# A change to a kernel

A Trainium2 kernel in raw Bass. Each change is traced through the code before it is run; then its result is given, and at the end why.

## The inputs

From the reference program:

~~~python
D_MODEL = 1024
BATCH = 1
SEQ = 512
DEPTH = 2
N_A_LAYERS = DEPTH // 2
N_B_LAYERS = DEPTH - N_A_LAYERS
GDN_HEADS = 8
GDN_DK = 128
GDN_DV = 128
D_QK = GDN_HEADS * GDN_DK
D_VA = GDN_HEADS * GDN_DV
GDN_CONV_CH = 2 * D_QK + D_VA
GDN_IN = 2 * D_QK + 2 * D_VA + 2 * GDN_HEADS
CONV_WIDTH = 4
CHUNK = 64
MLA_HEADS = 8
Q_LORA = 512
KV_LORA = 256
D_NOPE = 128
D_ROPE = 64
D_V = 128
ROPE_THETA = 10000.0
Q_BLOCK = 128
N_EXPERTS = 64
TOP_K = 8
N_GROUPS = 8
TOPK_GROUPS = 4
D_EXPERT = 256
D_SHARED = 256
ROUTED_SCALE = 2.5
EXPERT_BLOCK = 128
DN_ALPHA = (2 * DEPTH) ** 0.25
DN_BETA = (8 * DEPTH) ** -0.25
EPS = 1e-6
LN_EPS = 1e-5
F32 = jnp.float32
kernel_name = 'yoco_gdn_mla_moe_deepnorm'
~~~

The reference program's inputs, by name, type and shape:

~~~text
x: float32 [1, 512, 1024]
a_w_in: float32 [1, 1024, 4112]
a_conv_w: float32 [1, 4, 3072]
a_A_log: float32 [1, 8]
a_dt_bias: float32 [1, 8]
a_onorm_w: float32 [1, 128]
a_w_out: float32 [1, 1024, 1024]
b_w_dq: float32 [1, 1024, 512]
b_qnorm_w: float32 [1, 512]
b_w_uq: float32 [1, 512, 1536]
b_w_o: float32 [1, 1024, 1024]
kv_w_dkv: float32 [1024, 320]
kv_norm_w: float32 [256]
kv_w_ukv: float32 [256, 2048]
ln1_g: float32 [2, 1024]
ln1_b: float32 [2, 1024]
ln2_g: float32 [2, 1024]
ln2_b: float32 [2, 1024]
moe_w_router: float32 [2, 1024, 64]
moe_router_bias: float32 [2, 64]
moe_w_gate: float32 [2, 64, 1024, 256]
moe_w_up: float32 [2, 64, 1024, 256]
moe_w_down: float32 [2, 64, 256, 1024]
moe_ws_gate: float32 [2, 1024, 256]
moe_ws_up: float32 [2, 1024, 256]
moe_ws_down: float32 [2, 256, 1024]
~~~

## The kernel

This version passes the check below. Parts that the changes do not touch are left out, as marked.

~~~python
from contextlib import ExitStack
import numpy as np
import concourse.bass as bass
from concourse import mybir
F32 = mybir.dt.float32
F32R = mybir.dt.float32r
U32 = mybir.dt.uint32
I32 = mybir.dt.int32
ALU = mybir.AluOpType
ACT = mybir.ActivationFunctionType
AX = mybir.AxisListType
P = 128
T = 512
TT = T // P
D = 1024
KD = D // P
H = 8
HG = 4
CHUNK = 64
CONV = 4
N_QKV = 3 * H
Q_LORA = 512
KQ = Q_LORA // P
KV_LORA = 256
KC = KV_LORA // P
D_ROPE = 64
RH = D_ROPE // 2
QH = P + D_ROPE
E = 64
GROUPS = 8
PER = E // GROUPS
TOP_GROUPS = 4
FE = 256
RING = 6
SLOTS_IN_RING = 12
EXPERT_SLOTS = ((0, 1, 2), (6, 7, 8), (3, 4, 5), (9, 10, 11))
UNIT = 2048
# ... lines 38 to 78 left out
        self.sem, self.base = sem, 0
def build(nc, a, out):
    ctx = ExitStack()
    with ctx:
        def sb(name, shape, dt=F32, scope=ctx):
            return scope.enter_context(nc.sbuf_tensor(name, shape, dt))
        def sem(name):
            return Count(ctx.enter_context(nc.semaphore(name)))
        def sb_both(name, shape, scope=ctx):
            with nc.sbuf_tensor(name + "_r", shape, F32R) as as_f32r:
                pass
            return sb(name, shape, scope=scope), as_f32r
        bank = [ctx.enter_context(nc.psum_tensor(f"bank{i}", [P, 512], F32)) for i in range(8)]
# ... lines 92 to 95 left out
        ring, ring_r = sb_both("ring", [P, SLOTS_IN_RING, UNIT])
        hT = ring[:, 8:10, :].rearrange("p a (k t) -> p (a k) t", t=T)
        resid = ring[:, 10:12, :].rearrange("p a (b d) -> p (a b) d", d=D)
        eps_col = sb("eps_col", [P, 2])
# ... lines 100 to 104 left out
        def heads(ap):
            return ap.rearrange("p (h q) -> p h q", q=P)
        def after(c, n):
            later = Count(c.sem)
            later.base = c.base + n
            return later
# ... lines 111 to 121 left out
        qkv_w_hi = sem("qkv_w_hi")
        qkv_w_lo = sem("qkv_w_lo")
# ... lines 124 to 134 left out
        ukv_ready = sem("ukv_ready")
        uq_ready = sem("uq_ready")
# ... lines 137 to 195 left out
        UNIT_UKV = len(units)
        for j in range(2):
            add_unit(rows_kp(a["kv_w_ukv"], 1024 * j, 1024), 1024, ukv_ready, 8 * (j + 1), next_slot())
        UNIT_UQ = len(units)
# ... lines 200 to 202 left out
        def slot_of(n):
            return place[n][0]
# ... lines 205 to 209 left out
        def loaded(n):
            slot, turn_no, _ = place[n]
            done = sum(1 for m in in_slot[slot][:turn_no] if not isinstance(m, tuple))
            return slot_loaded[slot].sem, LOADED * (done + 1)
        def unit_cols(n):
            width = units[n][1]
            k = units[n][0].shape[1]
            return ring[:, slot_of(n), 0:k * width].rearrange("p (k c) -> p k c", c=width)
# ... lines 218 to 236 left out
        def unit_wait(eng, n):
            eng.wait_ge(*loaded(n))
# ... lines 239 to 350 left out
        z_used = sem("z_used")
# ... lines 352 to 369 left out
        def z_cols(n):
            half, k = divmod(n, KD)
            slot = slot_of(12 + 2 * half)
# ... lines 373 to 397 left out
        def dve_z_lo(v, n):
            v.wait_ge(qkv_w_hi.sem, qkv_w_hi.base + 2 * N_QKV + n + 1)
            high, low = z_parts(n)
            nc.vector.tensor_tensor(two_halves(low), z_cols(n), two_halves(high).bitcast(F32), ALU.subtract).then_inc(qkv_w_lo.sem, 1)
        with nc.Block(name="gdn_projections") as block:
# ... lines 403 to 410 left out
            def _(act):
# ... lines 412 to 415 left out
                for n in range(2 * TT):
                    tt, half = divmod(n, 2)
                    act.wait_ge(tr_ready.sem, tr_ready.base + n + 1)
                    k, tok = slice(4 * half, 4 * half + 4), slice(tt * P, (tt + 1) * P)
# ... lines 420 to 466 left out
            def _(pe):
# ... lines 468 to 509 left out
                for n in range(2 * KD):
                    half, k = divmod(n, KD)
                    pe.wait_ge(qkv_w_lo.sem, qkv_w_lo.base + 2 * N_QKV + n + 1)
                    for tt in range(TT):
# ... lines 514 to 520 left out
                        out, tok = z_bank(half, tt)[:, :], slice(tt * P, (tt + 1) * P)
                        wh, wl = z_parts(n)
# ... lines 523 to 538 left out
            def _(v):
                for n in range(2 * TT):
                    tt, half = divmod(n, 2)
                    v.wait_ge(hT_hi.sem, hT_hi.base + n + 1)
                    k, tok = slice(4 * half, 4 * half + 4), slice(tt * P, (tt + 1) * P)
# ... lines 544 to 606 left out
        core = ExitStack()
# ... lines 608 to 613 left out
        attnT, S = ([pair(f"{n}{b}_") for b in range(2)] for n in ("attnT", "S"))
# ... lines 615 to 661 left out
        with nc.Block(name="gdn_delta_rule") as block:
# ... lines 663 to 681 left out
            def _(pe):
# ... lines 683 to 693 left out
                def gate_rows(s):
                    tt, g, tok, b = tile(s)
# ... lines 696 to 698 left out
                def keys_queries(s, half):
                    tt, g, tok, b = tile(s)
# ... lines 701 to 710 left out
                def gain_rows(s):
                    tt, g, tok, b = tile(s)
# ... lines 713 to 718 left out
                def keys_T(s):
                    tt, g, tok, b = tile(s)
# ... lines 721 to 723 left out
                def product(s, level):
                    tt, g, tok, b = tile(s)
# ... lines 726 to 732 left out
                def transpose_X(s, level):
                    tt, g, tok, b = tile(s)
# ... lines 735 to 737 left out
                def inverse(s, level):
                    tt, g, tok, b = tile(s)
# ... lines 740 to 750 left out
                def values_keys(s):
                    tt, g, tok, b = tile(s)
# ... lines 753 to 759 left out
                def from_state(s, c):
                    tt, g, tok, b = tile(s)
# ... lines 762 to 778 left out
                def from_values(s, c):
                    tt, g, tok, b = tile(s)
# ... lines 781 to 818 left out
            def _(act):
                def decay(s):
                    tt, g, tok, b = tile(s)
# ... lines 822 to 835 left out
                for kind, (rows, b) in enumerate(((row_parts, bank[2]), (row_parts2, bank[6]))):
                    act.wait_ge(row_made.sem, row_made.base + kind + 1)
                    nc.scalar.copy(rows, heads(b[0:H, :])).then_inc(row_copied.sem, 1)
                for s in both(0):
                    decay(s)
                for tt in range(TT):
                    for level in range(LV):
                        for s in both(tt):
                            _, g, _, b = tile(s)
                            act.wait_ge(prod_ready.sem, prod_ready.base + lev(s, level, LV) + 1)
                            nc.scalar.copy(prod_vnew[g][:, :, :], heads(b[1][:, :])).then_inc(prod_copied.sem, 1)
                            if level > 0:
                                act.wait_ge(y_ready.sem, y_ready.base + lev(s, level - 1, LV - 1) + 1)
                                nc.scalar.copy(Y[g][:, :, :], heads(b[2][:, :])).then_inc(y_copied.sem, 1)
# ... lines 850 to 852 left out
                        elif level == 2:
                            act.wait_ge(rms_in.sem, rms_in.base + TT - 1)
                            nc.scalar.activation(o_rms[:, 0:TT - 1, :], o_rms[:, 0:TT - 1, :], ACT.Sqrt, bias=eps_col[:, 0:1]).then_inc(rms_out.sem, 1)
                        elif level > 2 and tt == TT - 1:
                            open_gate(level - 3)
                    for s in both(tt):
# ... lines 859 to 861 left out
                        nc.scalar.copy(v_tok[:, tt, HG * g:HG * g + HG, :], heads(b[1][:, :])).then_inc(uw_copied.sem, 1)
                    for c in range(2):
# ... lines 864 to 866 left out
                        for s in both(tt):
                            _, g, _, b = tile(s)
                            act.wait_ge(scan_ready.sem, scan_ready.base + ev(s, c) + 1)
                            nc.scalar.copy(v_tok[R, tt, HG * g:HG * g + HG, :], heads(b[3][R, :])).then_inc(o_copied.sem, 1)
            @block.vector
            def _(v):
                def decay_arg(s):
                    tt, g, tok, b = tile(s)
# ... lines 875 to 878 left out
                    nc.vector.tensor_tensor(sym[g], upper[g] if tt > 0 else heads(b[0][:, :]), per_head(gcol[:, tt, HG * g:HG * g + HG]), ALU.subtract).then_inc(arg_done.sem, 1)
                def decayed(s, half):
                    tt, g, tok, b = tile(s)
# ... lines 882 to 888 left out
                def weighted(s):
                    tt, g, tok, b = tile(s)
# ... lines 891 to 896 left out
                    nc.vector.tensor_tensor(sym[g], sym[g], per_head(k_gain[:, tt, HG * g:HG * g + HG]), ALU.mult).then_inc(w_scaled.sem, 1)
                def first_X(s):
                    tt, g, tok, b = tile(s)
# ... lines 900 to 905 left out
                def first_Y(s):
                    tt, g, tok, b = tile(s)
                    link(v, "dve", nc.vector.tensor_tensor(Y[g][:, :, :], sym[g], planes(C_MT), ALU.mult))
                    nc.vector.tensor_tensor(Y[g][:, :, :], diag[g], Y[g][:, :, :], ALU.subtract).then_inc(xy_done.sem, 1)
                def scale_keys(s):
                    tt, g, tok, b = tile(s)
# ... lines 912 to 915 left out
                    nc.vector.tensor_tensor(keg_wT[g][:, :, :], heads(b[0][:, :]), per_head(ecol[:, 0, tt, hs]), ALU.mult).then_inc(k_scaled.sem, 1)
# ... lines 917 to 936 left out
                for tt in range(TT):
                    for level in range(LV):
                        for s in both(tt):
                            _, g, _, b = tile(s)
                            v.wait_ge(xy_ready.sem, xy_ready.base + lev(s, level, LV) + 1)
                            if level < LV - 1:
                                nc.vector.tensor_tensor(X[g][:, :, :], X[g][:, :, :], heads(b[3][:, :]), ALU.subtract).then_inc(xy_done.sem, 1)
                            else:
                                nc.vector.tensor_tensor(Y[g][:, :, :], Y[g][:, :, :], heads(b[2][:, :]), ALU.subtract).then_inc(xy_done.sem, 1)
# ... lines 946 to 967 left out
                    for c in range(2):
                        R = slice(c * CHUNK, (c + 1) * CHUNK)
                        for s in both(tt):
                            _, g, _, b = tile(s)
                            v.wait_ge(ws_ready.sem, ws_ready.base + ev(s, c) + 1)
                            nc.vector.tensor_tensor(prod_vnew[g][R, :, :], v_tok[R, tt, HG * g:HG * g + HG, :], heads(b[0][R, :]), ALU.subtract).then_inc(vnew_done.sem, 1)
                        if tt + 1 < TT:
                            first_X(2 * tt + 2 + c)
                        for s in both(tt) if (tt, c) != (TT - 1, 1) else ():
# ... lines 977 to 979 left out
                            nc.vector.tensor_tensor(state[g][:, :, :], sdec[g], heads(b[1][:, :]), ALU.add).then_inc(state_done.sem, 1)
# ... lines 981 to 986 left out
            def _(pool):
                def mask(s, level):
                    tt, g, tok, b = tile(s)
# ... lines 990 to 996 left out
                def diagonal(s):
                    tt, g, tok, b = tile(s)
                    if tt > 0:
                        pool.wait_ge(w_scaled.sem, w_scaled.base + s + 1)
                    nc.gpsimd.tensor_tensor(diag[g], planes(C_ID), per_head(k_gain[:, tt, HG * g:HG * g + HG]), ALU.mult).then_inc(diag_done.sem, 1)
                def upper_part(s):
                    tt, g, tok, b = tile(s)
# ... lines 1004 to 1007 left out
                def scale_values(s):
                    tt, g, tok, b = tile(s)
                    hs = slice(HG * g, HG * g + HG)
                    nc.gpsimd.tensor_tensor(v_tok[:, tt, hs, :], v_tok[:, tt, hs, :], per_head(k_norm[:, tt, hs]), ALU.mult).then_inc(v_scaled.sem, 1)
                def decay_queries(s):
                    tt, g, tok, b = tile(s)
                    hs = slice(HG * g, HG * g + HG)
                    nc.gpsimd.tensor_tensor(qkT[:, hs, tok], qkT[:, hs, tok], eg_row[g][:, :, :], ALU.mult).then_inc(q_decayed.sem, 1)
# ... lines 1016 to 1025 left out
                for tt in range(TT):
# ... lines 1027 to 1042 left out
                    for c in range(2):
                        for s in both(tt) if (tt, c) != (TT - 1, 1) else ():
# ... lines 1045 to 1047 left out
                            nc.gpsimd.tensor_tensor(sdec[g], state[g][:, :, :], eg_last[:, tt % 2, g, :, c:c + 1].to_broadcast([P, HG, P]), ALU.mult).then_inc(state_decayed.sem, 1)
# ... lines 1049 to 1057 left out
        (hT_ready, hT_copied, scores_done, sel_done, count_ready, count_done, xg_cleared, silu2_done, hm_done,
         hmT_ready, hmT_copied, w_done, w_stored, token_done, token_T, lists_done,
         slots_ready, index_done, list_copied, out_list_done, xgT_ready, xgT_hi, hmT_hi, xgT_copied, slot_w_done, y_done, scattered, pool_tick, bias_in,
         gathered0, gathered1, sum_stored0, sum_stored1) = m_.values()
        gathered, sum_stored = (gathered0, gathered1), (sum_stored0, sum_stored1)
        mixed_added = sem("mixed_added")
        def mixer_out(name, layer, mix_h, mix_l, w_hi):
# ... lines 1065 to 1067 left out
            stats = sb(f"ln1_stats_{layer}", [P, TT, 16], scope=ln)
            u0 = UNIT_OUT[layer]
            gated = layer == 0
            def w_cols(n):
                half, k = divmod(n, KD)
                slot = slot_of(u0 + 2 * half)
                return ring[:, slot:slot + 2, k * 256:(k + 1) * 256]
            def w_low(n):
                half, k = divmod(n, KD)
                slot = slot_of(u0 + 2 * half)
                return ring_r[:, slot:slot + 2, k * 256:(k + 1) * 256]
# ... lines 1079 to 1081 left out
            def act_w_hi(act, first, last):
                for n in range(first, last):
                    half, k = divmod(n, KD)
                    if k == 0:
                        unit_wait(act, u0 + 2 * half)
                        unit_wait(act, u0 + 2 * half + 1)
                    nc.scalar.copy(w_high(n).rearrange("p (u c) -> p u c", u=2), w_cols(n)).then_inc(w_hi_done.sem, 1)
            def w_lo(v, n):
                v.wait_ge(w_hi_done.sem, w_hi_done.base + n + 1)
                nc.vector.tensor_tensor(w_low(n), w_cols(n), w_high(n).rearrange("p (u c) -> p u c", u=2).bitcast(F32), ALU.subtract).then_inc(w_lo_done.sem, 1)
            with nc.Block(name=name) as block:
# ... lines 1093 to 1099 left out
                def _(pe):
                    if gated:
                        pe_gated(pe, 0)
                    for n in range(2 * TT):
# ... lines 1104 to 1108 left out
                        out, tok = bank[4 + n % 2][:, :], slice(tt * P, (tt + 1) * P)
                        for k in range(KD):
# ... lines 1111 to 1113 left out
                            wh, wl = w_high(m), w_low(m)
                            nc.tensor.matmul(out, lhsT=mix_l[:, k, tok], rhs=wh, start=k == 0, stop=False)
                            nc.tensor.matmul(out, lhsT=mix_h[:, k, tok], rhs=wl, start=False, stop=False)
                            last = nc.tensor.matmul(out, lhsT=mix_h[:, k, tok], rhs=wh, start=False, stop=k == KD - 1)
# ... lines 1118 to 1123 left out
                        elif tt >= 1:
# ... lines 1125 to 1129 left out
                def _(v):
# ... lines 1131 to 1135 left out
                    for tt in range(TT):
# ... lines 1137 to 1144 left out
                        dve_layer_norm(v, tt, stats, gain, bias)
                        if gated and tt == 0:
                            dve_last_squares(v)
                        elif gated and tt == 1:
                            v.wait_ge(rms_out.sem, rms_out.base + 2)
                            dve_rms_gain(v, slice(TT - 1, TT))
# ... lines 1151 to 1153 left out
                def _(act):
# ... lines 1155 to 1158 left out
                    for tt in range(TT):
                        if tt >= 1:
                            act_layer_norm(act, tt - 1, stats)
                        if gated and tt == 1:
                            act.wait_ge(rms_in.sem, rms_in.base + TT)
                            nc.scalar.activation(o_rms[:, TT - 1, :], o_rms[:, TT - 1, :], ACT.Sqrt, bias=eps_col[:, 0:1]).then_inc(rms_out.sem, 1)
                        if gated and tt + 1 < TT:
                            act_gated_hi(act, tt + 1)
                        if tt >= 1:
                            act_rows(act, tt - 1)
# ... lines 1169 to 1176 stand in the diff
            mixed_added.base += 2 * TT
            hT_ready.base += 2 * TT
            hT_copied.base += 2 * TT
            w_hi_done.base += 2 * KD
# ... lines 1181 to 1184 left out
        small_in.base = SMALL_0
# ... lines 1186 to 1191 left out
        w_hi_done = sem("w_hi_done")
        w_lo_done = sem("w_lo_done")
        def dve_last_squares(v):
            o, sq = v_tok[:, TT - 1, :, :], heads(o_sq[:, :])
# ... lines 1196 to 1207 left out
        def act_gated_hi(act, tt):
            if tt == 0:
                act.wait_ge(onorm_in.sem, onorm_in.base + 16)
            for half in range(2):
                n = 2 * tt + half
                act.wait_ge(tr_ready.sem, tr_ready.base + n + 1)
                nc.scalar.activation(gated_h[:, half * 4:half * 4 + 4, tt * P:(tt + 1) * P], heads(bank[n % 2][:, :]), ACT.Copy, scale=onorm[:, 0:1]).then_inc(gated_hi.sem, 1)
        def dve_gated_lo(v, tt):
            for half in range(2):
                n = 2 * tt + half
                v.wait_ge(gated_hi.sem, gated_hi.base + n + 1)
                k, tok = slice(half * 4, half * 4 + 4), slice(tt * P, (tt + 1) * P)
                nc.vector.scalar_tensor_tensor(out=gated_l[:, k, tok], in0=heads(bank[n % 2][:, :]), scalar=onorm[:, 0:1], in1=gated_h[:, k, tok].bitcast(F32), op0=ALU.mult, op1=ALU.subtract).then_inc(tr_copied.sem, 1)
# ... lines 1221 to 1226 left out
        def moe(layer):
# ... lines 1228 to 1231 left out
            stats = sb(f"ln2_stats_{layer}", [P, TT, 16], scope=ln)
# ... lines 1233 to 1250 left out
            remaining = sb(f"remaining_{layer}", [P, 2, T // 2], scope=mo)
# ... lines 1252 to 1276 left out
            def item_units(r, i, shared):
# ... lines 1278 to 1281 left out
                return slot_of(n0), slot_of(n0 + 2), arrived
            def gate_up_cols(slot, c0, width):
                j, c0 = divmod(c0, HALF)
                return ring[:, slot + j, :].rearrange("p (g c) -> p g c", g=2)[:, :, c0:c0 + width]
# ... lines 1286 to 1298 left out
            def pe_slots(pe, lists_wait, done):
                lists_wait(pe)
                for h in range(2):
                    last = nc.tensor.matmul(bank[5][:, T // 2:T // 2 + E], lhsT=spread[:, :, :].rearrange("p s h -> p (s h)"), rhs=const[:, C_ID, h * E:(h + 1) * E], start=h == 0, stop=h == 1)
# ... lines 1303 to 1313 left out
            def pe_gate_up(pe, r, i, shared=False, halfway=lambda: None):
# ... lines 1315 to 1325 left out
                for k in range(KD):
# ... lines 1327 to 1331 left out
                    else:
# ... lines 1333 to 1335 left out
                        wh, wl = gu_h[:, c, :, part * FE:(part + 1) * FE], gu_l[:, c, :, part * FE:(part + 1) * FE]
                        nc.tensor.matmul(out, lhsT=xl, rhs=wh, start=k == 0, stop=False)
                        nc.tensor.matmul(out, lhsT=xh, rhs=wl, start=False, stop=False)
                        last = nc.tensor.matmul(out, lhsT=xh, rhs=wh, start=False, stop=k == KD - 1)
# ... lines 1340 to 1382 left out
            def act_rows_T(act, r, i):
                for half in range(2):
# ... lines 1385 to 1387 left out
                    nc.scalar.copy(xgT_h[:, r % 2, 4 * half:4 * half + 4, :], heads(bank[2 + half][:, :])).then_inc(xgT_hi.sem, 1)
            def act_gu_hi(act, r, i, parts):
                gate_slot, _, arrived = item_units(r, i, False)
                for c in parts:
# ... lines 1392 to 1395 left out
                    nc.scalar.copy(gu_h[:, c, :, :], gate_up_cols(gate_slot, c * CH // 2, CH // 2)).then_inc(gu_hi.sem, 1)
            def act_down_hi(act, r, i, shared=False):
# ... lines 1398 to 1401 left out
                nc.scalar.copy(down_h[:, :], ring[:, down_slot, 0:CH]).then_inc(down_hi.sem, 1)
# ... lines 1403 to 1408 left out
            def act_hm_T(act, r, i, shared=False):
# ... lines 1410 to 1414 left out
                nc.scalar.copy(hmT_f[:, m % 2, :], bank[4][:, P:2 * P]).then_inc(hmT_hi.sem, 1)
# ... lines 1416 to 1465 left out
            def dve_index(v, done):
                nc.vector.tensor_scalar(index_all[:, :], bank[5][:, T // 2:T // 2 + E], -1.0, float(T), ALU.mult, ALU.add).then_inc(done.sem, 1)
# ... lines 1468 to 1474 left out
            def dve_rows_T(v, r, i):
                for half in range(2):
                    v.wait_ge(xgT_hi.sem, xgT_hi.base + 2 * r + 1 + half + 8 * i)
                    k = slice(4 * half, 4 * half + 4)
                    nc.vector.tensor_tensor(xgT_l[:, r % 2, k, :], heads(bank[2 + half][:, :]), xgT_h[:, r % 2, k, :].bitcast(F32), ALU.subtract).then_inc(xgT_copied.sem, 1)
            def dve_hm_T(v, r, i, shared=False):
                m = r if shared else TT + r
                v.wait_ge(hmT_hi.sem, hmT_hi.base + m + 1 + 4 * i)
                nc.vector.tensor_tensor(hmT_l[:, m % 2, :], bank[4][:, 0:P], hmT_h[:, m % 2, :].bitcast(F32), ALU.subtract).then_inc(hmT_copied.sem, 1)
            def dve_gu_lo(v, r, i, parts):
                gate_slot, _, _ = item_units(r, i, False)
                for c in parts:
                    v.wait_ge(gu_hi.sem, gu_hi.base + CH_GU * r + c + 1 + 4 * CH_GU * i)
                    nc.vector.tensor_tensor(gu_l[:, c, :, :], gate_up_cols(gate_slot, c * CH // 2, CH // 2), gu_h[:, c, :, :].bitcast(F32), ALU.subtract).then_inc(gu_lo.sem, 1)
            def dve_down_lo(v, r, i, shared=False):
# ... lines 1490 to 1492 left out
                nc.vector.tensor_tensor(down_l[:, :], ring[:, down_slot, 0:CH], down_h[:, :].bitcast(F32), ALU.subtract).then_inc(down_lo.sem, 1)
# ... lines 1494 to 1520 left out
            def dve_route(v, while_tokens_turn):
# ... lines 1522 to 1542 left out
                low = const[:, C_LOW, 0:GROUPS * GROUPS].unsqueeze(1).to_broadcast([P, TT, GROUPS * GROUPS])
# ... lines 1544 to 1590 left out
            def pool_gather(pool, r, i):
# ... lines 1592 to 1598 left out
                def move(n):
                    pool.indirect_dma_start(out=middle_rows(xg[r % 2], n), out_offset=None, in_=h_rows, in_offset=bass.IndirectOffsetOnAxis(ap=list_idx[0:n, r % 4:r % 4 + 1], axis=0),
                                                   bounds_check=T - 1, oob_is_err=False).then_inc(gathered[r % 2].sem, 16)
                pool_rows(pool, r, i, move)
            def pool_scatter(pool, r, i):
# ... lines 1604 to 1615 left out
                def move(n):
                    pool.indirect_dma_start(out=moe_sum, out_offset=bass.IndirectOffsetOnAxis(ap=out_idx[0:n, r % 2:r % 2 + 1], axis=0), in_=middle_rows(y[r % 2], n), in_offset=None,
                                                   bounds_check=T - 1, oob_is_err=False, compute_op=ALU.add).then_inc(scattered.sem, 16)
# ... lines 1619 to 1654 left out
            def sp_over(sp):
                weights = [a[w][layer].rearrange("e (p k) c -> e p (k c)", p=P) for w in ("moe_w_gate", "moe_w_up", "moe_w_down")]
                def expert(n, e):
                    sp.wait_ge(ov["free"].sem, ov["free"].base + n + 1 + e)
                    for j, slot in enumerate(OVER_SLOTS):
                        sp.dma_start(ring[:, slot, :], weights[j][bass.ds(e, 1), :, :].rearrange("e p c -> (e p) c")).then_inc(ov["weights"].sem, 16)
# ... lines 1661 to 1702 left out
            def act_over(act):
                def expert(n, e):
                    act.wait_ge(ov["rowsT"].sem, ov["rowsT"].base + n + 1 + e)
                    nc.scalar.copy(hT[:, 0:4, 0:P], heads(bank[2][:, :]))
                    nc.scalar.copy(hT[:, 4:8, 0:P], heads(bank[3][:, :])).then_inc(ov["rowsT_copied"].sem, 1)
# ... lines 1708 to 1710 left out
                    nc.scalar.copy(hT[:, 0:2, P:2 * P], heads(bank[4][:, 0:2 * P])).then_inc(ov["hmT_copied"].sem, 1)
# ... lines 1712 to 1716 left out
            def pool_over(pool):
                pool.sem_inc(ov["free"].sem, 1)
                def expert(n, e):
# ... lines 1720 to 1722 left out
                    pool.indirect_dma_start(out=xg[0][:, :], out_offset=None, in_=h_rows, in_offset=bass.IndirectOffsetOnAxis(ap=list_idx[:, 0:1], axis=0),
                                                   bounds_check=T - 1, oob_is_err=False).then_inc(ov["gathered"].sem, 16)
                    pool.wait_ge(ov["result"].sem, ov["result"].base + n + 1 + e)
                    bump(pool)
                    pool.indirect_dma_start(out=moe_sum, out_offset=bass.IndirectOffsetOnAxis(ap=list_idx[:, 0:1], axis=0), in_=y[0][:, :], in_offset=None,
                                                   bounds_check=T - 1, oob_is_err=False, compute_op=ALU.add).then_inc(ov["added"].sem, 16)
# ... lines 1729 to 1740 left out
            def act_normalise(act, tt):
# ... lines 1742 to 1744 left out
                nc.scalar.activation(r, r, ACT.Identity, bias=stats[:, tt, 15:16], scale=stats[:, tt, 14:15]).then_inc(ln_done.sem, 1)
# ... lines 1746 to 1764 left out
            with nc.Block(name=f"moe{layer}") as block:
                @block.sync
                def _(sp):
# ... lines 1768 to 1773 left out
                    def load_unit(r, i, j):
# ... lines 1775 to 1778 left out
                        for h in range(2):
                            w, c0 = (weights[h], j * HALF) if j < 2 else (weights[2], h * HALF)
                            sp.dma_start(ring[:, slot_of(n), h * HALF:(h + 1) * HALF], w[bass.ds(r + 4 * i, 1), :, c0:c0 + HALF].rearrange("e p c -> (e p) c")).then_inc(slot_loaded[slot_of(n)].sem, 16)
# ... lines 1782 to 1839 left out
                def _(act):
                    act.wait_ge(router_ready.sem, router_ready.base + 1)
                    nc.scalar.activation(scores[:, :, :], bank[2][:, 0:TT * E].rearrange("p (t e) -> p t e", e=E), ACT.Sigmoid).then_inc(scores_done.sem, 1)
# ... lines 1843 to 1865 left out
                    for tt in range(TT):
# ... lines 1867 to 1870 left out
                        else:
                            act_layer_norm(act, tt, stats)
# ... lines 1873 to 1875 left out
                def _(v):
# ... lines 1877 to 1879 left out
                    own(nc.vector.tensor_copy(remaining[:, 0, :], bank[5][:, 0:T // 2]))
# ... lines 1881 to 1914 left out
                    for tt in range(TT):
# ... lines 1916 to 1920 left out
                        else:
                            dve_layer_norm(v, tt, stats, gain, bias)
# ... lines 1923 to 1965 left out
        kT, kT_r = sb_both("kT", [P, H, T], scope=att)
        k_ropeT = sb("k_ropeT", [P, T], scope=att)
        v_all = ring[:, 6:8, :].rearrange("p a (b d) -> p (a b) d", d=D)
        qT, qT_r = sb_both("qT", [P, H, T], scope=att)
        q_ropeT = sb("q_ropeT", [P, H // 2, T], scope=att)
        mla = ExitStack()
        q_norm_w = sb("q_norm_w", [P, Q_LORA], scope=mla)
        ckv = sb("ckv", [P, TT, KV_LORA + D_ROPE], scope=mla)
        k_rope2 = sb("k_rope2", [P, TT, 2, D_ROPE], scope=mla)
# ... lines 1975 to 1982 stand in the diff
        cq_copied = sem("cq_copied")
        ms_done = sem("ms_done")
        root_done = sem("root_done")
        kv_normed = sem("kv_normed")
        q_normed = sem("q_normed")
        low_ready = sem("low_ready")
        low_copied = sem("low_copied")
        ukv_copied = sem("ukv_copied")
        uq_copied = sem("uq_copied")
# ... lines 1992 to 1997 stand in the diff
                pe.wait_ge(rotT_copied.sem, rotT_copied.base + j - 1)
            for tt in range(TT):
                last = nc.tensor.transpose(bank[6 + j % 2][:, tt * P:(tt + 1) * P], rot[:, tt, :, :].rearrange("p a d -> p (a d)"), ident)
            last.then_inc(rotT_ready.sem, 1)
        def copy_rotated(act, j):
            act.wait_ge(rotT_ready.sem, rotT_ready.base + j + 1)
            nc.scalar.copy(q_ropeT[:, j, :], bank[6 + j % 2][:, :]).then_inc(rotT_copied.sem, 1)
        with nc.Block(name="mla_projections") as block:
# ... lines 2006 to 2011 left out
            def _(pe):
                for j in range(2):
                    unit_wait(pe, UNIT_DKV + j)
                w_dkv = ring[:, slot_of(UNIT_DKV):slot_of(UNIT_DKV) + 2, 0:KD * DKV].rearrange("p j (k c) -> p k j c", c=DKV)
# ... lines 2016 to 2021 left out
                for n in range(2 * TT):
                    u, tt = divmod(n, TT)
                    if tt == 0:
                        unit_wait(pe, UNIT_DQ + u)
# ... lines 2026 to 2029 left out
                    w = unit_cols(UNIT_DQ + u)
# ... lines 2031 to 2033 left out
                for tt in range(TT):
                    pe.wait_ge(kv_normed.sem, kv_normed.base + tt + 1)
                    if tt >= 2:
                        pe.wait_ge(low_copied.sem, low_copied.base + tt - 1)
                    for j in range(KC):
                        nc.tensor.transpose(bank[tt % 2][:, j * P:(j + 1) * P], ckv[:, tt, j * P:(j + 1) * P], ident)
# ... lines 2040 to 2060 stand in the diff
                    pe.wait_ge(low_copied.sem, low_copied.base + TT + tt - 1)
                    for j in range(KQ):
                        last = nc.tensor.transpose(bank[tt % 2][:, j * P:(j + 1) * P], cq[:, tt, j * P:(j + 1) * P], ident)
                    last.then_inc(low_ready.sem, 1)
                pe.wait_ge(low_copied.sem, low_copied.base + 2 * TT)
                for j in range(4):
                    unit_wait(pe, UNIT_UQ + j)
                    w = unit_cols(UNIT_UQ + j)
                    for m in range(3):
                        n = 3 * j + m
                        if n < 2:
                            pe.wait_ge(ukv_copied.sem, ukv_copied.base + 15 + n)
                        else:
# ... lines 2074 to 2081 stand in the diff
                                    turn = w[:, k, :].rearrange("p (h c) -> p h c", c=QH)[:, :, P:QH]
                                    last = nc.tensor.matmul(b[:, tt * P:(tt + 1) * P], lhsT=cqT[:, k, tt * P:(tt + 1) * P], rhs=turn, start=k == 0, stop=k == KQ - 1)
                        last.then_inc(uq_ready.sem, 1)
                    if j >= 1:
                        rotated_T(pe, j - 1)
                rotated_T(pe, 3)
            @block.scalar
            def _(act):
                for tt in range(TT):
                    act.wait_ge(ckv_ready.sem, ckv_ready.base + tt + 1)
                    nc.scalar.copy(ckv[:, tt, :], bank[4 + tt % 2][:, 0:KV_LORA + D_ROPE]).then_inc(ckv_copied.sem, 1)
                for n in range(2 * TT):
                    u, tt = divmod(n, TT)
                    act.wait_ge(cq_ready.sem, cq_ready.base + n + 1)
                    nc.scalar.copy(cq[:, tt, u * 256:(u + 1) * 256], bank[4 + n % 2][:, 0:256]).then_inc(cq_copied.sem, 1)
                    if n == 2:
                        act.wait_ge(ms_done.sem, ms_done.base + TT)
# ... lines 2099 to 2116 stand in the diff
                        if j >= 1 or m >= 1:
                            act.wait_ge(uq_copied.sem, uq_copied.base + 3 * j + m)
# ... lines 2119 to 2127 stand in the diff
                    tt_(tmp1, x2, sin, ALU.mult)
                    tt_(out2, x2, cos, ALU.mult)
                    ins = tt_(tmp2, x1, sin, ALU.mult)
                    done(ins)
                    tt_(out1, out1, tmp1, ALU.subtract)
# ... lines 2133 to 2147 left out
                    c = ckv[:, tt, 0:KV_LORA]
                    nc.vector.scalar_tensor_tensor(out=c, in0=c, scalar=low_ms[:, 0, tt:tt + 1], in1=kv_norm_w[:, :], op0=ALU.mult, op1=ALU.mult).then_inc(kv_normed.sem, 1)
                for tt in range(TT):
                    v.wait_ge(cq_copied.sem, cq_copied.base + TT + tt + 1)
# ... lines 2152 to 2162 stand in the diff
                    v.wait_ge(uq_copied.sem, uq_copied.base + n)
                    if j >= 1:
                        v.wait_ge(rotT_ready.sem, rotT_ready.base + j)
                    b = bank[4 + n % 2][:, :].rearrange("p (t a d) -> p t a d", t=TT, a=2)
                    for side in range(2):
                        def count(ins, side=side):
                            if side:
                                ins.then_inc(uq_copied.sem, 1)
                                v.wait_ge(uq_copied.sem, uq_copied.base + n + 1)
                            else:
                                link(v, "dve", ins)
# ... lines 2174 to 2179 stand in the diff
        peak = sb("peak", [P, 3], scope=att)
        total = sb("total", [P, 3], scope=att)
        attended_h = sb("attended_h", [P, H, T], F32R, scope=att)
        attended_l = sb("attended_l", [P, H, T], F32R, scope=att)
# ... lines 2184 to 2199 left out
        with nc.Block(name="mla_attention") as block:
# ... lines 2201 to 2207 left out
            def _(pe):
# ... lines 2209 to 2224 left out
                for n in range(NA + 3):
                    if n < NA:
# ... lines 2227 to 2229 left out
                        width, q = (qt + 1) * P, slice(qt * P, (qt + 1) * P)
                        half = slice(64 * (h % 2), 64 * (h % 2) + 64)
                        nc.tensor.matmul(s_bank[n % 3][:, 0:width], lhsT=qT[:, h, q], rhs=kT[:, h, 0:width], start=True, stop=False)
                        nc.tensor.matmul(s_bank[n % 3][:, 0:width], lhsT=q_ropeT[half, h // 2, q], rhs=k_ropeT[half, 0:width], start=False, stop=True).then_inc(s_ready.sem, 1)
# ... lines 2234 to 2238 left out
            def _(v):
                def copy_out_lo(n):
                    qt, h = divmod(n, H)
                    q = slice(qt * P, (qt + 1) * P)
                    v.wait_ge(pv_hi.sem, pv_hi.base + n + 1)
                    nc.vector.tensor_tensor(attended_l[:, h, q], bank[4 + n % 2][:, 0:P], attended_h[:, h, q].bitcast(F32), ALU.subtract).then_inc(pv_copied.sem, 1)
# ... lines 2245 to 2266 left out
            def _(act):
                def copy_probs(n):
# ... lines 2269 to 2272 left out
                    nc.scalar.copy(probsT[:, n % 2, 0:qt + 1, :], heads(bank[2 + n % 2][:, 0:(qt + 1) * P])).then_inc(pT_copied.sem, 1)
                def copy_out(n):
                    qt, h = divmod(n, H)
                    act.wait_ge(pv_ready.sem, pv_ready.base + n + 1)
                    nc.scalar.copy(attended_h[:, h, qt * P:(qt + 1) * P], bank[4 + n % 2][:, 0:P]).then_inc(pv_hi.sem, 1)
# ... lines 2278 to 2294 left out
def kernel(**inputs):
# ... lines 2296 to 2302 left out
    out = nc.dram_tensor("out", (1, T, D), F32, kind="ExternalOutput").ap()
# ... lines 2304 to 2306 left out
~~~

## The check

Each version is built for the chip and then run in the instruction-level simulator with its race detector on. The run must end, and the outputs must be finite and agree with the reference within bounds. A version can fail by a data race, a semaphore race, a deadlock, NaN or inf, wrong values, a read of memory that it has not written, or a refusal by the build. The simulator fills memory that was never written with NaN and refuses most reads of bytes that still belong to an earlier tile. The race detector takes semaphore waits and drains, with what follows from them, as order. Queue order serves between TensorE's matmuls and transposes, except in the row-tile case below; on another engine it does not order a compute instruction's write after an earlier compute instruction's read, whatever the distance. It also counts as data races, when nothing orders them, two engines on one PSUM bank and 32-partition quadrant, reads included; two matmuls from different row tiles of one tiling mode into one bank and quadrant; and two Pool instructions in which different Q7 cores both read or both write the same 16 partitions, the cores being counted from each operand's start partition. A wait on an engine's compute instruction covers its earlier compute instructions. Most reads of SBUF or PSUM bytes last written under another tensor's name are refused, padding included.

## Change 1, to the kernel above

~~~diff
--- before.py
+++ after.py
@@ -1169,8 +1169,8 @@
                             if tt == TT - 1:
                                 act_layer_norm(act, TT - 1, stats)
                             act_store_rows(act, tt - 1)
+                    nc.scalar.activation(stats[0:1, 0, 15:16], eps_col[0:1, 0:1], ACT.Sigmoid)
                     act_rows(act, TT - 1)
-                    nc.scalar.activation(stats[0:1, 0, 15:16], eps_col[0:1, 0:1], ACT.Sigmoid)
                     act_store_rows(act, TT - 1)
             small_in.base += 32
             mix_ready.base += 2 * TT
@@ -1975,8 +1975,12 @@
         cq = sb("cq", [P, TT, Q_LORA], scope=mla)
         low_sq = sb("low_sq", [P, Q_LORA], scope=mla)
         low_ms = sb("low_ms", [P, 2, TT], scope=mla)
-        cT = sb("cT", [P, KC, T], scope=mla)
+        cT_h = sb("cT_h", [P, KC, T], F32R, scope=mla)
         cqT = sb("cqT", [P, KQ, T], scope=mla)
+        cqT_h = sb("cqT_h", [P, KQ, T], F32R, scope=mla)
+        cqT_l = sb("cqT_l", [P, KQ, T], F32R, scope=mla)
+        with nc.sbuf_tensor("cT_l", [P, KC, T], F32R) as cT_l:
+            pass
         rot = sb("rot", [P, TT, 2, D_ROPE], scope=mla)
         rot_tmp = sb("rot_tmp", [P, TT, 2, D_ROPE], scope=mla)
         ckv_copied = sem("ckv_copied")
@@ -1992,6 +1996,39 @@
         rotated = sem("rotated")
         rotT_ready = sem("rotT_ready")
         rotT_copied = sem("rotT_copied")
+        low_hi, up_hi, up_lo = (after(c, n) for c, n in ((z_used, 2 * (KD - 1)), (qkv_w_hi, 2 * N_QKV + 2 * KD), (qkv_w_lo, 2 * N_QKV + 2 * KD)))
+        def ukv_parts(j):
+            slot = slot_of(UNIT_UKV + j)
+            return [r[:, i, :].rearrange("p (k c) -> p k c", k=KC) for r, i in ((ring, slot), (ring_r, 8 + j), (ring_r, slot))]
+        def uq_parts(j):
+            slot = slot_of(UNIT_UQ + j)
+            raw, low = (r[:, slot, 0:KQ * 2 * QH].rearrange("p (k m c) -> p k m c", k=KQ, m=2)[:, :, :, 0:P] for r in (ring, ring_r))
+            return raw, ring_r[:, 8 + j % 2, 0:KQ * 2 * P].rearrange("p (k m c) -> p k m c", k=KQ, m=2), low
+        def act_ukv_hi(act, j, half):
+            if half == 0:
+                unit_wait(act, UNIT_UKV + j)
+            raw, high, _ = ukv_parts(j)
+            c = slice(512 * half, 512 * half + 512)
+            nc.scalar.copy(high[:, :, c], raw[:, :, c]).then_inc(up_hi.sem, 1)
+        def dve_ukv_lo(v, j, half):
+            v.wait_ge(up_hi.sem, up_hi.base + 2 * j + half + 1)
+            raw, high, low = ukv_parts(j)
+            c = slice(512 * half, 512 * half + 512)
+            nc.vector.tensor_tensor(low[:, :, c], raw[:, :, c], high[:, :, c].bitcast(F32), ALU.subtract).then_inc(up_lo.sem, 1)
+        def act_uq_hi(act, j):
+            unit_wait(act, UNIT_UQ + j)
+            if j < 2:
+                act.wait_ge(ukv_ready.sem, ukv_ready.base + 8 * (j + 1))
+            else:
+                act.wait_ge(uq_ready.sem, uq_ready.base + 3 * (j - 1))
+            raw, high, _ = uq_parts(j)
+            for m in range(2):
+                nc.scalar.copy(high[:, :, m, :], raw[:, :, m, :]).then_inc(up_hi.sem, 1)
+        def dve_uq_lo(v, j):
+            raw, high, low = uq_parts(j)
+            for m in range(2):
+                v.wait_ge(up_hi.sem, up_hi.base + 4 + 2 * j + m + 1)
+                nc.vector.tensor_tensor(low[:, :, m, :], raw[:, :, m, :], high[:, :, m, :].bitcast(F32), ALU.subtract).then_inc(up_lo.sem, 1)
         def rotated_T(pe, j):
             pe.wait_ge(rotated.sem, rotated.base + j + 1)
             if j >= 2:
@@ -2040,21 +2077,26 @@
                     nc.tensor.transpose(bank[tt % 2][:, KC * P:(KC + 1) * P], k_rope2[:, tt, :, :].rearrange("p a d -> p (a d)"), ident).then_inc(low_ready.sem, 1)
                 pe.wait_ge(low_copied.sem, low_copied.base + TT)
                 for j in range(2):
-                    unit_wait(pe, UNIT_UKV + j)
-                    w = unit_cols(UNIT_UKV + j)
+                    _, wh, wl = ukv_parts(j)
                     for m in range(8):
                         n = 8 * j + m
+                        if m in (0, 2):
+                            pe.wait_ge(up_lo.sem, up_lo.base + 2 * j + m // 2 + 1)
                         if n < 2:
                             pe.wait_ge(cq_copied.sem, cq_copied.base + 2 * TT - 1 + n)
                         else:
                             pe.wait_ge(ukv_copied.sem, ukv_copied.base + n - 1)
+                        out = bank[4 + n % 2][:, :]
                         for k in range(KC):
                             if m < HG:
-                                last = nc.tensor.matmul(bank[4 + n % 2][:, :], lhsT=w[:, k, m * 256:m * 256 + P], rhs=cT[:, k, :], start=k == 0, stop=k == KC - 1)
+                                w_h, w_l = wh[:, k, m * 256:m * 256 + P], wl[:, k, m * 256:m * 256 + P]
+                                pairs = ((w_l, cT_h[:, k, :]), (w_h, cT_l[:, k, :]), (w_h, cT_h[:, k, :]))
                             else:
-                                tt = m - HG
-                                values = w[:, k, :].rearrange("p (h c) -> p h c", c=256)[:, :, P:256]
-                                last = nc.tensor.matmul(bank[4 + n % 2][:, :], lhsT=cT[:, k, tt * P:(tt + 1) * P], rhs=values, start=k == 0, stop=k == KC - 1)
+                                tok = slice((m - HG) * P, (m - HG + 1) * P)
+                                v_h, v_l = (w[:, k, :].rearrange("p (h c) -> p h c", c=256)[:, :, P:256] for w in (wh, wl))
+                                pairs = ((cT_l[:, k, tok], v_h), (cT_h[:, k, tok], v_l), (cT_h[:, k, tok], v_h))
+                            for i, (lhsT, rhs) in enumerate(pairs):
+                                last = nc.tensor.matmul(out, lhsT=lhsT, rhs=rhs, start=k == 0 and i == 0, stop=k == KC - 1 and i == 2)
                         last.then_inc(ukv_ready.sem, 1)
                 for tt in range(TT):
                     pe.wait_ge(q_normed.sem, q_normed.base + tt + 1)
@@ -2074,8 +2116,12 @@
                             pe.wait_ge(uq_copied.sem, uq_copied.base + n - 1)
                         b = bank[4 + n % 2]
                         if m < 2:
+                            pe.wait_ge(up_lo.sem, up_lo.base + 4 + 2 * j + m + 1)
+                            _, wh, wl = uq_parts(j)
                             for k in range(KQ):
-                                last = nc.tensor.matmul(b[:, :], lhsT=w[:, k, m * QH:m * QH + P], rhs=cqT[:, k, :], start=k == 0, stop=k == KQ - 1)
+                                nc.tensor.matmul(b[:, :], lhsT=wl[:, k, m, :], rhs=cqT_h[:, k, :], start=k == 0, stop=False)
+                                nc.tensor.matmul(b[:, :], lhsT=wh[:, k, m, :], rhs=cqT_l[:, k, :], start=False, stop=False)
+                                last = nc.tensor.matmul(b[:, :], lhsT=wh[:, k, m, :], rhs=cqT_h[:, k, :], start=False, stop=k == KQ - 1)
                         else:
                             for tt in range(TT):
                                 for k in range(KQ):
@@ -2099,18 +2145,26 @@
                         nc.scalar.activation(low_ms[:, 0, :], low_ms[:, 0, :], ACT.Sqrt, bias=eps_col[:, 0:1], scale=1.0 / KV_LORA).then_inc(root_done.sem, 1)
                 act.wait_ge(ms_done.sem, ms_done.base + 2 * TT)
                 nc.scalar.activation(low_ms[:, 1, :], low_ms[:, 1, :], ACT.Sqrt, bias=eps_col[:, 0:1], scale=1.0 / Q_LORA).then_inc(root_done.sem, 1)
+                act_ukv_hi(act, 0, 0)
                 for tt in range(TT):
                     act.wait_ge(low_ready.sem, low_ready.base + tt + 1)
-                    nc.scalar.copy(cT[:, :, tt * P:(tt + 1) * P], heads(bank[tt % 2][:, 0:KC * P]))
-                    nc.scalar.copy(k_ropeT[:, tt * P:(tt + 1) * P], bank[tt % 2][:, KC * P:(KC + 1) * P]).then_inc(low_copied.sem, 1)
+                    nc.scalar.copy(k_ropeT[:, tt * P:(tt + 1) * P], bank[tt % 2][:, KC * P:(KC + 1) * P])
+                    nc.scalar.copy(cT_h[:, :, tt * P:(tt + 1) * P], heads(bank[tt % 2][:, 0:KC * P])).then_inc(low_hi.sem, 1)
+                act_ukv_hi(act, 0, 1)
                 for n in range(16):
                     j, m = divmod(n, 8)
                     act.wait_ge(ukv_ready.sem, ukv_ready.base + n + 1)
                     dst = kT[:, HG * j + m, :] if m < HG else v_all[:, m - HG, j * 512:(j + 1) * 512]
                     nc.scalar.copy(dst, bank[4 + n % 2][:, :]).then_inc(ukv_copied.sem, 1)
+                    if n in (1, 3):
+                        act_ukv_hi(act, 1, n // 2)
+                    elif n == 9:
+                        act_uq_hi(act, 0)
                 for tt in range(TT):
                     act.wait_ge(low_ready.sem, low_ready.base + TT + tt + 1)
-                    nc.scalar.copy(cqT[:, :, tt * P:(tt + 1) * P], heads(bank[tt % 2][:, :])).then_inc(low_copied.sem, 1)
+                    nc.scalar.copy(cqT[:, :, tt * P:(tt + 1) * P], heads(bank[tt % 2][:, :]))
+                    nc.scalar.copy(cqT_h[:, :, tt * P:(tt + 1) * P], heads(bank[tt % 2][:, :])).then_inc(low_hi.sem, 1)
+                act_uq_hi(act, 1)
                 for j in range(4):
                     for m in range(2):
                         act.wait_ge(uq_ready.sem, uq_ready.base + 3 * j + m + 1)
@@ -2119,9 +2173,15 @@
                         nc.scalar.copy(qT[:, 2 * j + m, :], bank[4 + (3 * j + m) % 2][:, :]).then_inc(uq_copied.sem, 1)
                     if j >= 1:
                         copy_rotated(act, j - 1)
+                    if j + 2 < 4:
+                        act_uq_hi(act, j + 2)
                 copy_rotated(act, 3)
             @block.vector
             def _(v):
+                def low_part(low, high, blocks, tt, n):
+                    v.wait_ge(low_hi.sem, low_hi.base + n + 1)
+                    tok = slice(tt * P, (tt + 1) * P)
+                    nc.vector.tensor_tensor(low[:, :, tok], heads(bank[tt % 2][:, 0:blocks * P]), high[:, :, tok].bitcast(F32), ALU.subtract).then_inc(low_copied.sem, 1)
                 def rotate(out1, out2, x1, x2, cos, sin, tmp1, tmp2, done):
                     tt_ = nc.vector.tensor_tensor
                     tt_(out1, x1, cos, ALU.mult)
@@ -2152,11 +2212,21 @@
                     link(v, "dve", nc.vector.tensor_tensor(low_sq[:, :], cq[:, tt, :], cq[:, tt, :], ALU.mult))
                     nc.vector.tensor_reduce(low_ms[:, 1, tt:tt + 1], low_sq[:, :], AX.X, ALU.add).then_inc(ms_done.sem, 1)
                     v.wait_ge(ms_done.sem, ms_done.base + TT + tt + 1)
+                dve_ukv_lo(v, 0, 0)
+                for tt in range(TT):
+                    low_part(cT_l, cT_h, KC, tt, tt)
+                dve_ukv_lo(v, 0, 1)
                 v.wait_ge(root_done.sem, root_done.base + 2)
                 link(v, "dve", nc.vector.reciprocal(low_ms[:, 1, :], low_ms[:, 1, :]))
                 for tt in range(TT):
                     c = cq[:, tt, :]
                     nc.vector.scalar_tensor_tensor(out=c, in0=c, scalar=low_ms[:, 1, tt:tt + 1], in1=q_norm_w[:, :], op0=ALU.mult, op1=ALU.mult).then_inc(q_normed.sem, 1)
+                dve_ukv_lo(v, 1, 0)
+                dve_ukv_lo(v, 1, 1)
+                dve_uq_lo(v, 0)
+                for tt in range(TT):
+                    low_part(cqT_l, cqT_h, KQ, tt, TT + tt)
+                dve_uq_lo(v, 1)
                 for j in range(4):
                     n = 3 * j + 2
                     v.wait_ge(uq_ready.sem, uq_ready.base + n + 1)
@@ -2174,6 +2244,8 @@
                         last = rotate(rot[:, :, side, 0:RH], rot[:, :, side, RH:], b[:, :, side, 0:RH], b[:, :, side, RH:], cos, sin,
                                       rot_tmp[:, :, side, 0:RH], rot_tmp[:, :, side, RH:], count)
                     last.then_inc(rotated.sem, 1)
+                    if j + 2 < 4:
+                        dve_uq_lo(v, j + 2)
         mla.close()
         probs = sb("probs", [P, 3, T], scope=att)
         probsT = sb("probsT", [P, 2, TT, P], scope=att)
~~~

### Trace

1. The hunks in order:
   - `mixer_out`: the dummy Sigmoid on `stats[0:1, 0, 15:16]` moves ahead of `act_rows(act, TT - 1)`.
   - Allocation: `cT` becomes `cT_h`; `cqT_h` and `cqT_l` are new; `cT_l` is opened and closed before `rot` and `rot_tmp`.
   - Helpers: `low_hi`, `up_hi`, `up_lo` sit on old semaphores; high parts go to `ring_r` slots 8 and 9, low parts in place.
   - PE: UKV and the UQ `m < 2` products become three F32R matmuls, banks 4 and 5.
   - ACT: high copies are interleaved, and `low_copied` moves to DVE.
   - DVE: `low_part`, `dve_ukv_lo` and `dve_uq_lo` are added.

2. Sigmoid move. Can it overwrite stats column 15 of tt=0 while something still reads it? Queue order does not close a write after a read on ACT. `act_rows(act, tt - 1)` has already run for rows 0 to 2. Row 0 needs PE's transposes of the normalised rows, which follow `ln_done`. Its body is left out, but it copies PE output and so needs a wait on PE. That chain orders the norm of tt=0, and any read in it, first.

3. `cT_l` overlay. `cT_l` is 2*512*4 = 4096 bytes. `rot` is 4*2*64*4 = 2048 and `rot_tmp` is 2048, so they fill exactly those bytes. Do the lives overlap? The k rotation may use `rot_tmp` (lines left out). It must precede the k_rope2 transposes, which PE starts after `kv_normed`; then `low_ready`, ACT, `low_hi`, and DVE's write of `cT_l`. Four `low_part` calls cover all 512 tokens by 2 blocks, so PE reads nothing under another name. The first later `rot` write waits for `uq_ready` 3, after every UKV matmul. `rotate` writes its outputs and temporaries before reading them. The overlay holds.

4. Banks 0 and 1. For tt=0 ACT copies `k_ropeT`, then `cT_h` with `low_hi` 1; DVE waits for 1, reads bank 0 and increments `low_copied`. PE at tt=2 waits for `low_copied` 1 before bank 0. A wait on ACT's second copy covers its first. At tt=3 bank 1 waits for 2. For the cq half, tt=2 waits for TT+1 = 5, given by DVE after `low_hi` 5. ACT is off each bank before DVE enters it, so no two engines share one.

5. UKV parts. Unit shape is k=2, width 1024, total 2048, matching `p (k c)`. Half 0 is columns 0:512, heads m=0,1; half 1 is heads 2,3. PE waits for `up_lo` 2j+1 at m=0 and 2j+2 at m=2; values at m>=4 come after both. `v_h` is [P,4,128], 512 columns, one bank. The high copy to `ring_r` slot 8 overwrites hT: ACT first waits for `cq_ready` 8, after PE's last hT matmul, and for `ms_done`. Slot 9 is covered too. The low write is in place under `ring_r`, after ACT read the same columns (`up_hi`), and each raw column is still under `ring` when DVE reads it. The other half's columns are different bytes.

6. UQ parts. 4*2*192 = 1536 elements match the unit; low writes touch only columns 0:128 of each 192, so the `m == 2` read of P:QH still sees DMA bytes under `ring`. High slots: j=0 slot 8 after `ukv_ready` 8; j=1 slot 9 after 16; j=2 slot 8 after `uq_ready` 3; j=3 slot 9 after 6. DVE's reads of the old high part precede PE's matmuls through `up_lo`, so these waits cover them.

7. Reloads. UKV slots are released at `ukv_ready` 8*(j+1), after PE, hence after DVE and ACT. The UQ release lines are left out; the final `uq_ready` of each unit carries the same chain. PE's dropped UKV `unit_wait` is replaced by ACT's, then `up_hi` and `up_lo`.

8. Is there a cycle?
   - DVE takes `up_hi` 1, which ACT gives after `ms_done` 8; then four low parts; then `up_hi` 2, after ACT's tt loop.
   - PE runs n=0,1 with `up_lo` 1. ACT at n=1 gives `up_hi` 3. PE n=2 needs `up_lo` 2, already given. ACT at n=3 gives 4.
   - PE n=8 needs 3 and n=10 needs 4. ACT at n=9 gives 5 and 6; DVE then does the cq parts, which need PE after n=15 and do not block it.
   - PE n=3 of UQ needs `up_lo` 7, given before DVE's j loop. n=6 needs 9, after DVE j=0 and ACT `act_uq_hi(2)`, which needs `uq_ready` 3. n=9 needs 11, after DVE j=1; ACT's `copy_rotated(0)` needs PE's `rotated_T` after n=5, and n=5 needs only `uq_copied` 4, from ACT n=3.
   No cycle forms.

9. Semaphore bases. `up_hi` and `up_lo` start at 48+16 = 64, matching `dve_z_lo` and PE waits whose last n=15 gives 64. `low_hi` starts at `z_used` + 14; the `z_used` increments are left out, so 14 cannot be confirmed or refuted. Each reused counter has one incrementing engine in this block.

10. Operands and space. Both sides of each new matmul are F32R, written as F32R by ACT or DVE. `start` is true only for k=0's first product. Each low part has at most one PSUM input. Growth is 16384 bytes. Printed MLA tensors: ring 98304, kT and qT 32768, rope tensors 10240, MLA scope about 52 KB including `rot`, about 193.6 KB against the about 208 KiB usable that the Trainium skill's SBUF page gives. Persistent tensors are partly left out, so the total cannot be formed; about 19 KB remains for them.

11. Forecast: no printed line gives a fault. The riskiest access is `cT_l` over `rot` and `rot_tmp`, closed by `v.wait_ge(uq_ready.sem, uq_ready.base + n + 1)` after and by the `low_hi` wait before. The remaining doubts are the `z_used` offset and the space total. A pass is expected.

Verdict before the run: it passes the check (chance of passing: 79 in 100).

### Result

The version passed the check.

## Why change 1 passed

A near version failed with a data race:

~~~text
RaceCondition: Single-core race (core 0)
READ(ring) without proper synchronization with prior op WRITE(ring) that updates slot_loaded4 to 688, but this READ only waited on slot_loaded4 >= 672. The prior op is SDMA packets on HWDGE queue of SP (qSPDynamicHW) engines 0,1,2,3,4,5,6,7,8,9,10,11,12,13,14,15 (#678 on engine 0).
Prior Instruction I-8111 :  SP DMACopy wait:S[ukv_ready]>=8 out=[dt.float32@ring_set+8192:[[24576, 128], [256, 4], [1, 256]]] in=[dt.float32@in_b_w_o_set:[[1024, 128], [131072, 4], [1, 256]]] queue=qSPDynamicHW mode=Copy oob_is_err=True cce_op=AluOpType.bypass single_packet=False ant_dge_precooked=True  update:S[slot_loaded4]+=16
[cut]
~~~

From that version to this one:

~~~diff
--- before.py
+++ after.py
@@ -1997,5 +1997,5 @@
         rotT_ready = sem("rotT_ready")
         rotT_copied = sem("rotT_copied")
-        low_hi, up_hi, up_lo = (after(c, n) for c, n in ((z_used, 2 * (KD - 1)), (qkv_w_hi, 2 * N_QKV + 2 * KD), (w_hi_done, 0)))
+        low_hi, up_hi, up_lo = (after(c, n) for c, n in ((z_used, 2 * (KD - 1)), (qkv_w_hi, 2 * N_QKV + 2 * KD), (qkv_w_lo, 2 * N_QKV + 2 * KD)))
         def ukv_parts(j):
             slot = slot_of(UNIT_UKV + j)
~~~

The easiest place to break was the choice of counter for `up_lo`. The block adds 12 increments to it: 4 from `dve_ukv_lo` and 8 from `dve_uq_lo`. This version puts them on `qkv_w_lo` at 2 * 24 + 16 = 64, the value the projections leave behind. No printed later line waits on that counter.

The near version used `(w_hi_done, 0)`. `mixer_out` advances `w_hi_done.base` by only `2 * KD` = 16, its own copies. The 12 MLA increments would therefore leave the semaphore 12 ahead when layer 1's mixer begins. `w_lo` waits for `w_hi_done.base + n + 1`, so n = 0 to 11 could pass before ACT had copied anything. `w_lo` has no load wait of its own and gets arrival only through ACT's `unit_wait`.

The message fits. The `in_b_w_o` DMA writes ring offset 8192, slot 4, and raises `slot_loaded4` to 688, while a ring read is covered only to 672. The reader is cut off; likely it is DVE's `w_cols(n)` read in `w_lo`.

The deciding rule comes from the code: increments added to a reused counter must be counted, in the base or in the number added to it, in every later wait that is to cover newer work. The Trainium skill's DMA page adds that only the full completion increment shows that data landed.

On a chip. No chip run of this version is shown, and a pass in the simulator leaves that open.

The trace in hindsight. The forecast was right. Step 9 came nearest the deciding point: it recounted the start value 64 and one incrementing engine per block. It did not ask who waits on those semaphores afterwards, which is what the near version broke. The pass settles step 9's open `z_used` offset and step 10's space total for this build. Recounted, `cT_l` is 4096 bytes against 2048 + 2048, and growth is 16384 bytes. Steps 2, 3, 7 and 9 leaned partly on left-out lines: the bodies of `act_rows` and `act_layer_norm`, the k rotation, the UQ slot release and the `z_used` increments.

To carry over. When a change reuses an old semaphore through a shifted base, count the increments it adds and check every later wait on that semaphore, especially one through which another engine indirectly learns that a DMA has landed.
